# A change to a kernel

A Trainium2 kernel in Tile. Each change is traced through the code before it is run; then its result is given, and at the end why.

## The inputs

From the reference program:

~~~python
D_MODEL = 1024
BATCH = 1
SEQ = 256
DEPTH = 2
N_MIXERS = 2
N_HEADS = 8
HEAD_DIM = D_MODEL // N_HEADS
ATTN_WIDTH = N_HEADS * HEAD_DIM
BLOCK = 256
TOPK_BLOCKS = 3
QUERY_CHUNK = 32
CONV_WIDTH = 3
D_FF = int(math.ceil((8 * D_MODEL / 3) / 256) * 256)
N_ATTN_LAYERS = (DEPTH + 1) // 2
N_CONV_LAYERS = DEPTH // 2
EPS = 1e-6
kernel_name = "hybrid_moba_shortconv_adaln"
_drawn_inputs = setup_inputs
def setup_inputs(seed: int = 0) -> dict:
    key = jax.random.key(seed)
    ks = jax.random.split(key, 16)
    f32 = jnp.float32
    nrm = lambda k, shape, s: (jax.random.normal(k, shape, f32) * s)
    return {
        "x": nrm(ks[0], (BATCH, SEQ, D_MODEL), 1.0),
        "c": nrm(ks[1], (BATCH, D_MODEL), 1.0),
        "w_ada": nrm(ks[2], (DEPTH, D_MODEL, 6 * D_MODEL), 0.5 * D_MODEL ** -0.5),
        "b_ada": nrm(ks[3], (DEPTH, 6 * D_MODEL), 0.02),
        "norm_mix": 1.0 + nrm(ks[4], (DEPTH, D_MODEL), 0.02),
        "norm_ffn": 1.0 + nrm(ks[5], (DEPTH, D_MODEL), 0.02),
        "w_qkv": nrm(ks[6], (N_ATTN_LAYERS, D_MODEL, 3 * ATTN_WIDTH), D_MODEL ** -0.5),
        "w_o": nrm(ks[7], (N_ATTN_LAYERS, ATTN_WIDTH, D_MODEL), ATTN_WIDTH ** -0.5),
        "q_gain": 1.0 + nrm(ks[8], (N_ATTN_LAYERS, HEAD_DIM), 0.02),
        "k_gain": 1.0 + nrm(ks[9], (N_ATTN_LAYERS, HEAD_DIM), 0.02),
        "w_in": nrm(ks[10], (N_CONV_LAYERS, D_MODEL, 3 * D_MODEL), D_MODEL ** -0.5),
        "conv_w": nrm(ks[11], (N_CONV_LAYERS, CONV_WIDTH, D_MODEL), CONV_WIDTH ** -0.5),
        "w_out": nrm(ks[12], (N_CONV_LAYERS, D_MODEL, D_MODEL), D_MODEL ** -0.5),
        "w_gate_up": nrm(ks[13], (DEPTH, D_MODEL, 2 * D_FF), D_MODEL ** -0.5),
        "w_down": nrm(ks[14], (DEPTH, D_FF, D_MODEL), D_FF ** -0.5),
    }
def setup_inputs(seed=0):
    import zlib
    import numpy as np
    out = dict(_drawn_inputs(seed))
    spreads = {}
    factors = {'norm_mix': 4.619, 'norm_ffn': 6.491, 'q_gain': 8.0, 'k_gain': 8.0}
    for name, (base, spread) in spreads.items():
        noise = np.random.default_rng([zlib.crc32(name.encode()), seed]).standard_normal(out[name].shape)
        drawn = base * np.exp(spread * noise) if base else spread * noise
        out[name] = __import__('jax').numpy.asarray(drawn.astype(out[name].dtype))
    for name, factor in factors.items():
        out[name] = (out[name] * factor).astype(out[name].dtype)
    return out
~~~

## The kernel

This version passes the check below.

~~~python
from contextlib import ExitStack
import concourse.bass as bass
import concourse.tile as tile
from concourse import mybir
from concourse._compat import with_exitstack
from concourse.masks import make_identity
F32 = mybir.dt.float32
F32R = mybir.dt.float32r
BF16 = mybir.dt.bfloat16
AF = mybir.ActivationFunctionType
ALU = mybir.AluOpType
AX = mybir.AxisListType
P = 128
S = 256
D = 1024
KD = D // P
H = 8
HD = 128
DEPTH = 2
D_FF = 2816
KF = D_FF // P
CW = 256
EPS = 1e-6
MASKED = -1e30
SH_M, SC_M, G_M, SH_F, SC_F, G_F = range(6)
@with_exitstack
def trunk_kernel(ctx: ExitStack, tc: tile.TileContext, x, c, w_ada, b_ada, norm_mix, norm_ffn, w_qkv, w_o,
                 q_gain, k_gain, w_in, conv_w, w_out, w_gate_up, w_down, out):
    nc = tc.nc
    const = ctx.enter_context(tc.tile_pool(name="const", bufs=1))
    wpool = ctx.enter_context(tc.tile_pool(name="wpool", bufs=1))
    act = ctx.enter_context(tc.tile_pool(name="act", bufs=1))
    tmp = ctx.enter_context(tc.tile_pool(name="tmp", bufs=2))
    psum = ctx.enter_context(tc.tile_pool(name="psum", bufs=1, space=bass.MemoryType.PSUM))
    def ps_gemm(name):
        return psum.tile([P, 2, CW], F32, tag="gemm", name=name, bufs=4)
    def ps_misc(name):
        return psum.tile([P, 512], F32, tag="misc", name=name, bufs=2)
    def ps_alt2(name):
        return psum.tile([P, 2, CW], F32, tag="alt", name=name, bufs=2)
    def ps_alt(name):
        return psum.tile([P, 512], F32, tag="alt", name=name, bufs=2)
    crow = const.tile([KD, P], F32, name="crow")
    nc.sync.dma_start(crow, c[0].rearrange("(j p) -> j p", p=P))
    ident = const.tile([P, P], F32, name="ident")
    make_identity(nc, ident)
    one = const.tile([P, 1], F32, name="one")
    nc.vector.memset(one, 1.0)
    one_b = const.tile([P, 1], BF16, name="one_b")
    nc.vector.memset(one_b, 1.0)
    inv_d = const.tile([P, 1], F32, name="inv_d")
    nc.vector.memset(inv_d, 1.0 / D)
    eps = const.tile([P, 1], F32, name="eps")
    nc.vector.memset(eps, EPS)
    causal = const.tile([P, P], F32, name="causal")
    nc.gpsimd.memset(causal, 0.0)
    nc.gpsimd.affine_select(out=causal, in_=causal, pattern=[[-1, P]], compare_op=ALU.is_ge, fill=MASKED, base=0,
                            channel_multiplier=1)
    mask_r = const.tile([P, P], F32R, name="mask_r")
    ident_r = const.tile([P, P], F32R, name="ident_r")
    def columns(rows, n, name):
        dst = const.tile([P, n], F32, name=name)
        ps = ps_misc(name + "_ps")
        nc.tensor.transpose(ps[:, :n], rows[:n], ident[:n, :n])
        nc.vector.tensor_copy(dst, ps[:, :n])
        return dst
    c_ps = ps_misc("c_ps")
    nc.tensor.transpose(c_ps[:, :KD], crow, ident[:KD, :KD])
    sc = const.tile([P, KD], F32, name="sc")
    nc.scalar.activation(sc, c_ps[:, :KD], AF.Silu)
    def load(src, nk, ncol, name):
        wf = wpool.tile([P, 8, CW], F32, tag="wf", name=name, bufs=5)
        flat = wf.rearrange("p k c -> p (k c)")[:, :nk * ncol].rearrange("p (k c) -> p k c", c=ncol)
        nc.sync.dma_start(flat, src.rearrange("(k p) c -> p k c", p=P))
        return flat
    def prep(src, nk, name):
        wf = load(src, nk, CW, "wf_" + name)
        wh = wpool.tile([P, 8, CW], F32R, tag="wh", name="wh_" + name, bufs=3)
        wl = wpool.tile([P, 8, CW], F32R, tag="wl", name="wl_" + name, bufs=3)
        split_w(wf, wh, wl, nk)
        return wh, wl
    def split_w(wf, wh, wl, nk):
        half = nk // 2
        for a, b in ((0, half), (half, nk)):
            nc.scalar.activation(wh[:, a:b], wf[:, a:b], AF.Copy)
            nc.vector.tensor_sub(wl[:, a:b], wf[:, a:b], wh[:, a:b].bitcast(F32))
    mod = const.tile([P, DEPTH * 48], F32, name="mod")
    acc_of = {}
    def ada_piece(l, part, i):
        w = load(w_ada[l, i * 256:(i + 1) * 256, part * D:(part + 1) * D], 2, D, f"wa_{l}_{part}_{i}")
        if i == 0:
            acc_of[l, part] = tmp.tile([P, D], F32, tag="acc", name=f"acc_{l}_{part}", bufs=1)
        acc = acc_of[l, part]
        for kk in range(2):
            k = 2 * i + kk
            if k == 0:
                nc.vector.tensor_scalar(acc, w[:, kk], sc[:, k:k + 1], None, op0=ALU.mult)
            else:
                nc.vector.scalar_tensor_tensor(acc, w[:, kk], sc[:, k:k + 1], acc, op0=ALU.mult, op1=ALU.add)
        if i == 3:
            ps = ps_misc(f"mod_ps_{l}_{part}")
            parts = [tmp.tile([P, D], BF16, tag=f"part{n}", name=f"part{n}_{l}_{part}", bufs=1) for n in range(3)]
            for n, p in enumerate(parts):
                if n < 2:
                    nc.scalar.activation(p, acc, AF.Copy)
                    nc.vector.tensor_sub(acc if n == 0 else parts[2], acc, p)
            for j in range(KD):
                for n, p in enumerate(parts):
                    nc.tensor.matmul(ps[:, j:j + 1], p[:, j * P:(j + 1) * P], one_b, start=n == 0, stop=n == 2)
            col = l * 48 + part * KD
            nc.vector.tensor_add(mod[:, col:col + KD], ps[:, :KD], b_cols[:, col:col + KD])
            if part in (SC_M, SC_F):
                g = v_cols[:, (0 if part == SC_M else 16) + l * KD:][:, :KD]
                nc.vector.scalar_tensor_tensor(mod[:, col:col + KD], mod[:, col:col + KD], 1.0, g,
                                               op0=ALU.add, op1=ALU.mult)
    def mcol(l, part, k):
        i = l * 48 + part * KD + k
        return mod[:, i:i + 1]
    def ada_block(part, b):
        return load(w_ada[0, :, part * D + b * CW:][:, :CW], KD, CW, f"wa0_{part}_{b}")
    first = ada_block(SC_M, 0)
    brow = const.tile([DEPTH * 48, P], F32, name="brow")
    nc.sync.dma_start(brow, b_ada.rearrange("l (j p) -> (l j) p", p=P))
    vrow = const.tile([58, P], F32, name="vrow")
    nc.sync.dma_start(vrow[0:16], norm_mix.rearrange("l (j p) -> (l j) p", p=P))
    nc.sync.dma_start(vrow[16:32], norm_ffn.rearrange("l (j p) -> (l j) p", p=P))
    nc.sync.dma_start(vrow[32:56], conv_w[0].rearrange("w (j p) -> (w j) p", p=P))
    nc.sync.dma_start(vrow[56:57], q_gain)
    nc.sync.dma_start(vrow[57:58], k_gain)
    x_flat = act.tile([P, KD * (S + 2)], F32, tag="zh", name="x_tok")
    x_tok = x_flat[:, :2 * D].rearrange("p (t d) -> p t d", d=D)
    nc.sync.dma_start(x_tok, x[0].rearrange("(t p) d -> p t d", p=P))
    nc.vector.tensor_copy(mask_r, causal)
    nc.vector.tensor_copy(ident_r, ident)
    b_cols = columns(brow, DEPTH * 48, "b_cols")
    v_cols = columns(vrow, 58, "v_cols")
    qg = const.tile([P, 1], F32, name="qg")
    nc.vector.tensor_scalar(qg, v_cols[:, 56:57], HD ** -0.5, None, op0=ALU.mult)
    kg = v_cols[:, 57:58]
    def conv_col(j, k):
        return v_cols[:, 32 + j * KD + k:][:, :1]
    chunks = []
    def add(key, src, nk=KD):
        chunks.append(("w", key, src, nk))
    def ada(l, part):
        return [("a", l, part, i) for i in range(4)]
    def mix(adas, ws, skip=0):
        done = 0
        for i, w in enumerate(ws):
            chunks.append(w)
            want = (len(adas) * max(i + 1 - skip, 0)) // (len(ws) - skip)
            chunks.extend(adas[done:want])
            done = want
    def w(key, src, nk=KD):
        return ("w", key, src, nk)
    qkv = []
    for n, t in ((1, "k"), (2, "v")):
        for j in range(4):
            qkv.append(w((t, j), w_qkv[0][:, n * D + j * CW:][:, :CW]))
    mix(ada(0, G_M) + ada(0, SC_F), qkv)
    mix(ada(0, SH_F), [w(("o", j), w_o[0][:, j * CW:][:, :CW]) for j in range(4)])
    def ffn_chunks(l):
        gu, dn = [], []
        for j in range(KF // 2):
            gu.append(w(("g", l, j), w_gate_up[l][:, j * CW:][:, :CW]))
            gu.append(w(("u", l, j), w_gate_up[l][:, D_FF + j * CW:][:, :CW]))
        for j in range(4):
            for i, (a, n) in enumerate(((0, 8), (8, 8), (16, 6))):
                dn.append(w(("d", l, j, i), w_down[l][a * P:(a + n) * P, j * CW:(j + 1) * CW], n))
        return gu, dn
    gu, dn = ffn_chunks(0)
    mix(ada(0, G_F) + ada(1, SH_M) + ada(1, SC_M), gu, 4)
    mix(ada(1, G_M), dn)
    cin = []
    for j in range(4):
        for n, t in ((1, "cg"), (2, "cu"), (0, "cb")):
            cin.append(w((t, j), w_in[0][:, n * D + j * CW:][:, :CW]))
    mix(ada(1, SC_F), cin, 4)
    mix(ada(1, SH_F), [w(("co", j), w_out[0][:, j * CW:][:, :CW]) for j in range(4)])
    gu, dn = ffn_chunks(1)
    mix(ada(1, G_F), gu, 4)
    mix([], dn)
    ready = {}
    pos = [0]
    order = [i for i, ch in enumerate(chunks) if ch[0] == "w"]
    place = {chunks[i][1]: n for n, i in enumerate(order)}
    AHEAD = 2
    def produce(upto):
        while pos[0] < len(chunks) and pos[0] <= upto:
            ch = chunks[pos[0]]
            if ch[0] == "a":
                ada_piece(*ch[1:])
            else:
                ready[ch[1]] = prep(ch[2], ch[3], "_".join(map(str, ch[1])))
            pos[0] += 1
    def get(key):
        n = place[key]
        produce(order[min(n + AHEAD, len(order) - 1)])
        return ready.pop(key)
    def mm3(ps, lhs, rhs, first, last):
        (ah, al), (bh, bl) = lhs, rhs
        nc.tensor.matmul(ps, ah, bh, start=first, stop=False, skip_group_check=True)
        nc.tensor.matmul(ps, ah, bl, start=False, stop=False, skip_group_check=True)
        nc.tensor.matmul(ps, al, bh, start=False, stop=last, skip_group_check=True)
    def feat_gemm(parts, xs, nk):
        xh, xl = xs
        for k in range(nk):
            for ps, (wh, wl) in parts:
                for o in range(2):
                    cs = slice(o * P, (o + 1) * P)
                    mm3(ps[:, o], (wh[:, k, cs], wl[:, k, cs]), (xh[:, k], xl[:, k]),
                        k == 0 and o == 0, k == nk - 1)
    def tok_gemm(parts, xs, nk):
        xh, xl = xs
        for k in range(nk):
            for ps, (wh, wl) in parts:
                for t in range(2):
                    ts = slice(t * P, (t + 1) * P)
                    mm3(ps[:, t], (xh[:, k, ts], xl[:, k, ts]), (wh[:, k], wl[:, k]),
                        k == 0 and t == 0, k == nk - 1)
    def new_pair(tag, name, nk):
        return (act.tile([P, nk, S], F32R, tag=tag + "h", name=name + "h"),
                act.tile([P, nk, S], F32R, tag=tag + "l", name=name + "l"))
    RAW = KD * (S + 2)
    def wide_pair(name):
        flat = [act.tile([P, RAW], F32R, tag="z" + p, name=name + p) for p in "hl"]
        return (tuple(f[:, :KD * S].rearrange("p (k s) -> p k s", s=S) for f in flat),
                tuple(f.rearrange("p (k s) -> p k s", s=S + 2) for f in flat))
    def raw_in(pair):
        flat = [t.rearrange("p k s -> p (k s)") for t in pair]
        return tuple(f[:, KF * S - RAW:].rearrange("p (k s) -> p k s", s=S + 2) for f in flat)
    xT = act.tile([P, KD, S], F32, name="xT")
    def rstd_rows(r, name):
        ps = ps_misc(name)
        for t in range(2):
            nc.tensor.transpose(ps[:, t * P:(t + 1) * P], r[:, t:t + 1].to_broadcast([P, P]), ident)
        return ps[:, :S]
    def modulated_tile(hs, l, sh, scl, rows, k, name):
        t = tmp.tile([P, S], F32, tag="t", name="t_" + name, bufs=3)
        nc.vector.scalar_tensor_tensor(t, xT[:, k], mcol(l, scl, k), rows, op0=ALU.mult, op1=ALU.mult)
        nc.scalar.activation(hs[0][:, k], t, AF.Identity, bias=mcol(l, sh, k))
        nc.vector.scalar_tensor_tensor(hs[1][:, k], t, mcol(l, sh, k), hs[0][:, k].bitcast(F32),
                                       op0=ALU.add, op1=ALU.subtract)
    def modulated(l, sh, scl, rows, name):
        hs = new_pair("h", name, KD)
        for k in range(KD):
            modulated_tile(hs, l, sh, scl, rows, k, f"{name}_{k}")
        return hs
    class Norm:
        def __init__(self, name, l, sh, scl, raw):
            self.name, self.n, self.l, self.sh, self.scl, self.raw = name, 0, l, sh, scl, raw
        def take(self, k):
            sq = tmp.tile([P, S], F32, tag="sq", name=f"sq_{self.name}_{k}", bufs=2)
            nc.scalar.activation(sq, xT[:, k], AF.Square)
            if self.n == 0:
                self.sum = sq
            elif self.n == 1:
                s = tmp.tile([P, S], F32, tag="ssum", name=f"ss_{self.name}_{k}", bufs=1)
                nc.gpsimd.tensor_tensor(s, self.sum, sq, op=ALU.add)
                self.sum = s
            elif self.n < KD - 1:
                nc.gpsimd.tensor_tensor(self.sum, self.sum, sq, op=ALU.add)
            else:
                self.last = sq
            self.n += 1
            rh, rl = self.raw
            a = mcol(self.l, self.scl, k)
            nc.scalar.activation(rh[:, k, :S], xT[:, k], AF.Copy, scale=a)
            nc.vector.scalar_tensor_tensor(rl[:, k, :S], xT[:, k], a, rh[:, k, :S].bitcast(F32), op0=ALU.mult,
                                           op1=ALU.subtract)
            if k == 5:
                i = self.l * 48 + self.sh * KD
                sh = mod[:, i:i + KD].unsqueeze(2).to_broadcast([P, KD, 2])
                nc.scalar.activation(rh[:, :, S:], sh, AF.Copy)
                nc.vector.tensor_sub(rl[:, :, S:], sh, rh[:, :, S:].bitcast(F32))
        def rstd(self):
            ps = ps_misc("ms_" + self.name)
            for t in range(2):
                ts = slice(t * P, (t + 1) * P)
                nc.tensor.matmul(ps[:, t:t + 1], self.sum[:, ts], inv_d, start=True, stop=False)
                nc.tensor.matmul(ps[:, t:t + 1], self.last[:, ts], inv_d, start=False, stop=True)
            sd = tmp.tile([P, 2], F32, tag="sd", name="sd_" + self.name)
            r = tmp.tile([P, 2], F32, tag="rs", name="rs_" + self.name)
            with tc.high_priority(400):
                nc.scalar.activation(sd, ps[:, :2], AF.Sqrt, bias=eps)
                nc.vector.reciprocal(r, sd)
            self.r = r
        def rows(self):
            rows = tmp.tile([P, S], F32, tag="rrow", name="rrow_" + self.name, bufs=1)
            rr = rstd_rows(self.r, "rr_" + self.name)
            with tc.high_priority(400):
                nc.scalar.activation(rows, rr, AF.Copy)
            return rows
    def residual(ps, l, gate, k):
        nc.vector.scalar_tensor_tensor(xT[:, k], ps, mcol(l, gate, k), xT[:, k], op0=ALU.mult, op1=ALU.add)
    def out_proj(keys, xs, l, gate, done):
        groups = [[0, 1], [2], [3]] if len(keys[0]) == 1 else [[j] for j in range(4)]
        for js in groups:
            pss = {(j, o): psum.tile([P, S], F32, tag="gemm", name=f"op_{keys[j][0][0][0]}_{l}_{j}_{o}", bufs=4)
                   for j in js for o in range(2)}
            base = 0
            total = sum(nk for _, nk in keys[0])
            for i, (_, nk) in enumerate(keys[0]):
                ws = {j: get(keys[j][i][0]) for j in js}
                tiles = [(j, o, k) for j in js for o in range(2) for k in range(nk)]
                if js[0] == 0:
                    tiles.sort(key=lambda t: t[2])
                for j, o, k in tiles:
                    wh, wl = ws[j]
                    cs = slice(o * P, (o + 1) * P)
                    mm3(pss[j, o], (wh[:, k, cs], wl[:, k, cs]), (xs[0][:, base + k], xs[1][:, base + k]),
                        base + k == 0, base + k == total - 1)
                base += nk
            for (j, o), ps in pss.items():
                residual(ps, l, gate, 2 * j + o)
                done(2 * j + o)
    def split(dst, k, src, name, psum_src=False):
        nc.scalar.activation(dst[0][:, k], src, AF.Copy)
        nc.vector.tensor_sub(dst[1][:, k], src, dst[0][:, k].bitcast(F32))
    def raw_gemm(keys, norm, name):
        raw = norm.raw
        pss = [[psum.tile([P, S + 2], F32, tag="gemm", name=f"raw_{name}_{i}{o}", bufs=4) for o in range(2)]
               for i in range(2)]
        ws = [get(k) for k in keys]
        for k in range(KD):
            if k == 2:
                norm.rstd()
            if k == 4:
                rows = norm.rows()
                with tc.high_priority(400):
                    hs = modulated(norm.l, norm.sh, norm.scl, rows, name)
            for ps, (wh, wl) in zip(pss, ws):
                for o in range(2):
                    cs = slice(o * P, (o + 1) * P)
                    mm3(ps[o], (wh[:, k, cs], wl[:, k, cs]), (raw[0][:, k], raw[1][:, k]), k == 0, k == KD - 1)
        res = []
        for i, tag in enumerate("sa"):
            y = tmp.tile([P, 2, S], F32, tag=tag, name=f"rawy_{name}_{i}")
            b = tmp.tile([P, 2], F32, tag="rawb", name=f"rawb_{name}_{i}")
            for o in range(2):
                nc.vector.tensor_copy(b[:, o:o + 1], pss[i][o][:, S:S + 1])
                nc.vector.tensor_mul(y[:, o], pss[i][o][:, :S], rows)
            res.append((y, b))
        return res[0], res[1], hs
    def ffn(l, norm, av, done):
        for j in range(KF // 2):
            if j == 0:
                (s, bs), (a, ba), hs = raw_gemm([("g", l, j), ("u", l, j)], norm, f"f{l}")
                for o in range(2):
                    nc.scalar.activation(s[:, o], s[:, o], AF.Silu, bias=bs[:, o:o + 1])
                    nc.vector.scalar_tensor_tensor(a[:, o], a[:, o], ba[:, o:o + 1], s[:, o], op0=ALU.add,
                                                   op1=ALU.mult)
            else:
                new = ps_alt2 if j == 1 else ps_gemm
                pg, pu = new(f"pg_{l}_{j}"), new(f"pu_{l}_{j}")
                feat_gemm([(pg, get(("g", l, j)))], hs, KD)
                feat_gemm([(pu, get(("u", l, j)))], hs, KD)
                s = tmp.tile([P, 2, S], F32, tag="s", name=f"s_{l}_{j}")
                nc.scalar.activation(s, pg, AF.Silu)
                a = tmp.tile([P, 2, S], F32, tag="a", name=f"a_{l}_{j}")
                nc.vector.tensor_mul(a, s, pu)
            split(av, slice(2 * j, 2 * j + 2), a, f"{l}_{j}")
        out_proj([[(("d", l, j, i), n) for i, n in enumerate((8, 8, 6))] for j in range(4)], av, l, G_F, done)
    def mod_block(ps, part, b):
        col = part * KD + 2 * b
        m = mod[:, col:col + 2]
        nc.vector.tensor_add(m, ps, b_cols[:, col:col + 2])
        if part == SC_M:
            nc.vector.scalar_tensor_tensor(m, m, 1.0, v_cols[:, 2 * b:2 * b + 2], op0=ALU.add, op1=ALU.mult)
    def on_vector(part, b, w):
        acc = tmp.tile([P, 2, P], F32, tag="t", name=f"acc_{part}_{b}", bufs=3)
        for k in range(KD):
            for o in range(2):
                wo = w[:, k, o * P:(o + 1) * P]
                if k == 0:
                    nc.vector.tensor_scalar(acc[:, o], wo, sc[:, k:k + 1], None, op0=ALU.mult)
                else:
                    nc.vector.scalar_tensor_tensor(acc[:, o], wo, sc[:, k:k + 1], acc[:, o], op0=ALU.mult, op1=ALU.add)
        ps = ps_misc(f"mod_ps_{part}_{b}")
        for o in range(2):
            nc.tensor.matmul(ps[:, o:o + 1], acc[:, o], one, start=True, stop=True)
        mod_block(ps[:, :2], part, b)
    def on_tensor(part, b, w):
        ps = ps_alt(f"mod_ps_{part}_{b}")
        for k in range(KD):
            nc.tensor.matmul(ps[:, :CW], sc[:, k:k + 1].to_broadcast([P, P]), w[:, k], start=k == 0, stop=k == KD - 1)
        cols = tmp.tile([P, 2], F32, tag="mx", name=f"cols_{part}_{b}")
        for o in range(2):
            diag = tmp.tile([P, P], F32, tag="sqh", name=f"diag_{part}_{b}_{o}")
            nc.vector.scalar_tensor_tensor(diag, ps[:, o * P:(o + 1) * P], 1.0, ident, op0=ALU.mult, op1=ALU.mult,
                                           accum_out=cols[:, o:o + 1])
        mod_block(cols, part, b)
    def x_features(b):
        ps = ps_alt(f"xT_ps_{b}")
        for kk in range(2):
            for t in range(2):
                nc.tensor.transpose(ps[:, kk * S + t * P:][:, :P], x_tok[:, t, (2 * b + kk) * P:][:, :P], ident)
        nc.scalar.activation(xT[:, 2 * b:2 * b + 2], ps.rearrange("p (k s) -> p k s", s=S), AF.Copy)
    hs = new_pair("h", "m0", KD)
    pqs = [ps_gemm(f"pq_{j}") for j in range(4)]
    on_tensor(SC_M, 0, first)
    ssq = const.tile([P, 2], F32, name="ssq0")
    for t in range(2):
        sq = tmp.tile([P, D], F32, tag="acc", name=f"sq0_{t}", bufs=1)
        nc.scalar.activation(sq, x_tok[:, t], AF.Square, accum_out=ssq[:, t:t + 1])
    std = const.tile([P, 2], F32, name="std0")
    nc.scalar.activation(std, ssq, AF.Sqrt, bias=eps, scale=1.0 / D)
    rstd0 = const.tile([P, 2], F32, name="rstd0")
    nc.vector.reciprocal(rstd0, std)
    x_features(0)
    rows0 = rstd_rows(rstd0, "rr_0")
    on_tensor(SH_M, 0, ada_block(SH_M, 0))
    for b in range(4):
        wf = load(w_qkv[0][b * CW:(b + 1) * CW, 0:D], 2, D, f"wf_q_{b}")
        wh = wpool.tile([P, 8, CW], F32R, tag="wh", name=f"wh_q_{b}", bufs=3)
        wl = wpool.tile([P, 8, CW], F32R, tag="wl", name=f"wl_q_{b}", bufs=3)
        for kk in range(2):
            modulated_tile(hs, 0, SH_M, SC_M, rows0, 2 * b + kk, f"m0_{2 * b + kk}")
        split_w(wf.rearrange("p k (j c) -> p (k j) c", c=CW), wh, wl, 8)
        for kk in range(2):
            k = 2 * b + kk
            for j in range(4):
                for t in range(2):
                    ts = slice(t * P, (t + 1) * P)
                    mm3(pqs[j][:, t], (hs[0][:, k, ts], hs[1][:, k, ts]), (wh[:, 4 * kk + j], wl[:, 4 * kk + j]),
                        k == 0 and t == 0, k == KD - 1)
            if kk == 0 and b < 3:
                x_features(b + 1)
                on_vector(SC_M, b + 1, ada_block(SC_M, b + 1))
                on_tensor(SH_M, b + 1, ada_block(SH_M, b + 1))
    qT = act.tile([P, 2, H, S], F32, tag="ah", name="qkT")
    vp = act.tile([P, 2 * D + H * 3 * P], F32, tag="al", name="vp")
    v_sb = vp[:, :2 * D].rearrange("p (t d) -> p t d", d=D)
    probs = vp[:, 2 * D:].rearrange("p (h s) -> p h s", s=3 * P)
    rq = const.tile([P, 4, 2, 2], F32, name="rq")
    def tok_rstd(dst, src, name):
        ss = tmp.tile([P, 4], F32, tag="ss", name="ss_" + name)
        for t in range(2):
            for h in range(2):
                sq = tmp.tile([P, HD], F32, tag="sqh", name=f"sqh_{name}_{t}{h}")
                nc.scalar.activation(sq, src[:, t, h * HD:(h + 1) * HD], AF.Square,
                                     accum_out=ss[:, 2 * t + h:2 * t + h + 1])
        sd = tmp.tile([P, 4], F32, tag="sd4", name="sd_" + name)
        nc.scalar.activation(sd, ss, AF.Sqrt, bias=eps, scale=1.0 / HD)
        nc.vector.reciprocal(dst, sd)
    def to_features(n, j, src):
        name = f"{n}_{j}"
        tk = tmp.tile([P, 2, CW], F32, tag="s", name="tk_" + name)
        if n == 0:
            tok_rstd(rq[:, j].rearrange("p t h -> p (t h)"), src, name)
            nc.scalar.activation(tk, src, AF.Copy)
        else:
            rk = tmp.tile([P, 4], F32, tag="rk", name="rk_" + name)
            tok_rstd(rk, src, name)
            for t in range(2):
                for h in range(2):
                    cs = slice(h * HD, (h + 1) * HD)
                    nc.vector.tensor_scalar(tk[:, t, cs], src[:, t, cs], rk[:, 2 * t + h:2 * t + h + 1], None,
                                            op0=ALU.mult)
        pt = ps_misc("pt_" + name)
        for h in range(2):
            for t in range(2):
                nc.tensor.transpose(pt[:, h * S + t * P:][:, :P], tk[:, t, h * HD:(h + 1) * HD], ident)
        nc.scalar.activation(qT[:, n, 2 * j:2 * j + 2], pt.rearrange("p (h s) -> p h s", s=S), AF.Copy,
                             scale=kg if n else qg)
    def softmax(h):
        q, k = qT[:, 0, h], qT[:, 1, h]
        ps = ps_alt(f"s_{h}")
        nc.tensor.matmul(ps[:, 0:P], q[:, 0:P], k[:, 0:P], start=True, stop=False, skip_group_check=True)
        nc.tensor.matmul(ps[:, P:3 * P], q[:, P:S], k, start=False, stop=False, skip_group_check=True)
        nc.tensor.matmul(ps[:, 0:P], ident_r, mask_r, start=False, stop=True, skip_group_check=True)
        nc.tensor.matmul(ps[:, 2 * P:3 * P], ident_r, mask_r, start=False, stop=True, skip_group_check=True)
        mx = tmp.tile([P, 2], F32, tag="mx", name=f"mx_{h}")
        nb = tmp.tile([P, 2], F32, tag="nb", name=f"nb_{h}")
        sums = tmp.tile([P, 2], F32, tag="sums", name=f"sums_{h}")
        rs = tmp.tile([P, 2], F32, tag="rsm", name=f"rsm_{h}")
        pr = tmp.tile([P, 3 * P], F32, tag="a", name=f"pr_{h}")
        spans = (slice(0, P), slice(P, 3 * P))
        for t, sp in enumerate(spans):
            nc.vector.reduce_max(mx[:, t:t + 1], ps[:, sp], axis=AX.X)
        r = rq[:, h // 2, :, h % 2]
        nc.vector.scalar_tensor_tensor(nb, mx, -1.0, r, op0=ALU.mult, op1=ALU.mult)
        for t, sp in enumerate(spans):
            nc.scalar.activation(pr[:, sp], ps[:, sp], AF.Exp, bias=nb[:, t:t + 1], scale=r[:, t:t + 1],
                                 accum_out=sums[:, t:t + 1])
        nc.vector.reciprocal(rs, sums)
        for t, sp in enumerate(spans):
            nc.vector.tensor_scalar(pr[:, sp], pr[:, sp], rs[:, t:t + 1], None, op0=ALU.mult)
        pt = ps_misc(f"prt_{h}")
        for i in range(3):
            nc.tensor.transpose(pt[:, i * P:(i + 1) * P], pr[:, i * P:(i + 1) * P], ident)
        nc.scalar.activation(probs[:, h], pt[:, :3 * P], AF.Copy)
    for j in range(4):
        to_features(0, j, pqs[j])
    for j in range(4):
        pk = ps_gemm(f"pk_{j}")
        tok_gemm([(pk, get(("k", j)))], hs, KD)
        to_features(1, j, pk)
        for h in (2 * j, 2 * j + 1):
            softmax(h)
    ov, _ = wide_pair("ov")
    for j in range(4):
        pv = ps_gemm(f"pv_{j}")
        tok_gemm([(pv, get(("v", j)))], hs, KD)
        nc.scalar.activation(v_sb[:, :, j * CW:(j + 1) * CW], pv, AF.Copy)
        for h in (2 * j, 2 * j + 1):
            po = ps_misc(f"po_{h}")
            cs = slice(h * HD, (h + 1) * HD)
            nc.tensor.matmul(po[:, :S], v_sb[:, 0, cs], probs[:, h, :S], start=True, stop=False)
            nc.tensor.matmul(po[:, P:S], v_sb[:, 1, cs], probs[:, h, S:], start=False, stop=True)
            split(ov, h, po[:, :S], f"o{h}")
    av = new_pair("a", "a0", KF)
    n0 = Norm("n0", 0, SH_F, SC_F, raw_in(av))
    out_proj([[(("o", j), KD)] for j in range(4)], ov, 0, G_M, n0.take)
    zv, zraw = wide_pair("zv")
    n1 = Norm("n1", 1, SH_M, SC_M, zraw)
    ffn(0, n0, av, n1.take)
    ups = [act.tile([P, 2, S + 2], F32, tag=f"up{i}", name=f"up{i}") for i in range(2)]
    for u in ups:
        nc.vector.memset(u[:, :, 0:2], 0.0)
    for j in range(4):
        up = ups[j % 2]
        if j == 0:
            (cg, bc), (cu, bu), hs = raw_gemm([("cg", j), ("cu", j)], n1, "m1")
            for o in range(2):
                nc.scalar.activation(cg[:, o], cg[:, o], AF.Identity, bias=bc[:, o:o + 1])
                nc.vector.scalar_tensor_tensor(up[:, o, 2:], cu[:, o], bu[:, o:o + 1], cg[:, o], op0=ALU.add,
                                               op1=ALU.mult)
        else:
            pc, pu = ps_gemm(f"pc_{j}"), ps_gemm(f"pu_{j}")
            feat_gemm([(pc, get(("cg", j)))], hs, KD)
            feat_gemm([(pu, get(("cu", j)))], hs, KD)
            cg = tmp.tile([P, 2, S], F32, tag="s", name=f"cg_{j}")
            nc.scalar.activation(cg, pc, AF.Copy)
            with tc.high_priority(400):
                nc.vector.tensor_mul(up[:, :, 2:], cg, pu)
        pb = ps_alt2(f"pb_{j}")
        feat_gemm([(pb, get(("cb", j)))], hs, KD)
        y = tmp.tile([P, 2, S], F32, tag="a", name=f"y_{j}")
        with tc.high_priority(400):
            for o in range(2):
                k = 2 * j + o
                nc.scalar.activation(y[:, o], up[:, o, 0:S], AF.Copy, scale=conv_col(0, k))
            for i in (1, 2):
                for o in range(2):
                    nc.vector.scalar_tensor_tensor(y[:, o], up[:, o, i:i + S], conv_col(i, 2 * j + o), y[:, o],
                                                   op0=ALU.mult, op1=ALU.add)
        z = tmp.tile([P, 2, S], F32, tag="s", name=f"z_{j}")
        with tc.high_priority(400):
            nc.vector.tensor_mul(z, y, pb)
            split(zv, slice(2 * j, 2 * j + 2), z, f"z{j}")
    av = new_pair("a", "a1", KF)
    n2 = Norm("n2", 1, SH_F, SC_F, raw_in(av))
    out_proj([[(("co", j), KD)] for j in range(4)], zv, 1, G_M, n2.take)
    of = out[0].rearrange("(t p) d -> p t d", p=P)
    o_sb = {}
    def store(k):
        ps = ps_misc(f"out_ps_{k}")
        for t in range(2):
            nc.tensor.transpose(ps[:, t * P:(t + 1) * P], xT[:, k, t * P:(t + 1) * P], ident)
        j, o = divmod(k, 2)
        if o == 0:
            o_sb[j] = tmp.tile([P, 2, 2 * P], F32, tag="s", name=f"osb_{j}")
        nc.scalar.activation(o_sb[j][:, :, o * P:(o + 1) * P], ps[:, :S].rearrange("p (t f) -> p t f", t=2), AF.Copy)
        if j == 3:
            nc.sync.dma_start(of[:, :, k * P:(k + 1) * P], o_sb[j][:, :, o * P:(o + 1) * P])
        elif o == 1:
            nc.sync.dma_start(of[:, :, j * 2 * P:(j + 1) * 2 * P], o_sb[j])
    ffn(1, n2, av, store)
_INS = ["x", "c", "w_ada", "b_ada", "norm_mix", "norm_ffn", "w_qkv", "w_o", "q_gain", "k_gain", "w_in", "conv_w",
        "w_out", "w_gate_up", "w_down"]
_OUTS = [((1, S, D), "float32")]
def kernel(**inputs):
    import numpy as _np
    import concourse.bacc as _bacc
    import concourse.tile as _tile
    from concourse import mybir as _mybir
    from concourse.bass_utils import run_bass_kernel_spmd as _run
    nc = _bacc.Bacc("TRN2", target_bir_lowering=False, num_devices=1)
    arrays, args = {}, []
    for name in _INS:
        a = _np.ascontiguousarray(inputs[name])
        arrays[f"in_{name}_dram"] = a
        args.append(nc.dram_tensor(f"in_{name}_dram", a.shape, _mybir.dt.from_np(a.dtype), kind="ExternalInput").ap())
    for i, (shape, dtype) in enumerate(_OUTS):
        dt = _mybir.dt.from_np(_np.dtype(dtype))
        args.append(nc.dram_tensor(f"out_{i}_dram", shape, dt, kind="ExternalOutput").ap())
    with _tile.TileContext(nc) as tc:
        trunk_kernel(tc, *args)
    r = _run(nc, [arrays], core_ids=[0])
    return r.results[0]["out_0_dram"]
~~~

## The check

Each version is built for the chip and then run in the instruction-level simulator with its race detector on. The run must end, and the outputs must be finite and agree with the reference within bounds. A version can fail by a data race, a semaphore race, a deadlock, NaN or inf, wrong values, a read of memory that it has not written, or a refusal by the build. The simulator fills memory that was never written with NaN and refuses most reads of bytes that still belong to an earlier tile. Tile gives a tile its slot at its first write; tiles of one tag take their slots in the order in which the code first writes them, while other ready work may be reordered; a deadlock over slots is found when the kernel is built.

## Change 1, to the kernel above

~~~diff
--- before.py
+++ after.py
@@ -86,6 +86,7 @@
             nc.vector.tensor_sub(wl[:, a:b], wf[:, a:b], wh[:, a:b].bitcast(F32))
     mod = const.tile([P, DEPTH * 48], F32, name="mod")
     acc_of = {}
+    late, gets = [], [0]
     def ada_piece(l, part, i):
         w = load(w_ada[l, i * 256:(i + 1) * 256, part * D:(part + 1) * D], 2, D, f"wa_{l}_{part}_{i}")
         if i == 0:
@@ -98,21 +99,26 @@
             else:
                 nc.vector.scalar_tensor_tensor(acc, w[:, kk], sc[:, k:k + 1], acc, op0=ALU.mult, op1=ALU.add)
         if i == 3:
-            ps = ps_misc(f"mod_ps_{l}_{part}")
             parts = [tmp.tile([P, D], BF16, tag=f"part{n}", name=f"part{n}_{l}_{part}", bufs=1) for n in range(3)]
             for n, p in enumerate(parts):
                 if n < 2:
                     nc.scalar.activation(p, acc, AF.Copy)
                     nc.vector.tensor_sub(acc if n == 0 else parts[2], acc, p)
-            for j in range(KD):
-                for n, p in enumerate(parts):
-                    nc.tensor.matmul(ps[:, j:j + 1], p[:, j * P:(j + 1) * P], one_b, start=n == 0, stop=n == 2)
-            col = l * 48 + part * KD
-            nc.vector.tensor_add(mod[:, col:col + KD], ps[:, :KD], b_cols[:, col:col + KD])
-            if part in (SC_M, SC_F):
-                g = v_cols[:, (0 if part == SC_M else 16) + l * KD:][:, :KD]
-                nc.vector.scalar_tensor_tensor(mod[:, col:col + KD], mod[:, col:col + KD], 1.0, g,
-                                               op0=ALU.add, op1=ALU.mult)
+            late.append((gets[0], l, part, parts))
+    def ada_end(l, part, parts):
+        ps = ps_misc(f"mod_ps_{l}_{part}")
+        for j in range(KD):
+            for n, p in enumerate(parts):
+                nc.tensor.matmul(ps[:, j:j + 1], p[:, j * P:(j + 1) * P], one_b, start=n == 0, stop=n == 2)
+        col = l * 48 + part * KD
+        nc.vector.tensor_add(mod[:, col:col + KD], ps[:, :KD], b_cols[:, col:col + KD])
+        if part in (SC_M, SC_F):
+            g = v_cols[:, (0 if part == SC_M else 16) + l * KD:][:, :KD]
+            nc.vector.scalar_tensor_tensor(mod[:, col:col + KD], mod[:, col:col + KD], 1.0, g,
+                                           op0=ALU.add, op1=ALU.mult)
+    def ada_ends(age=0):
+        while late and gets[0] - late[0][0] >= age:
+            ada_end(*late.pop(0)[1:])
     def mcol(l, part, k):
         i = l * 48 + part * KD + k
         return mod[:, i:i + 1]
@@ -170,13 +176,12 @@
         return gu, dn
     gu, dn = ffn_chunks(0)
     mix(ada(0, G_F) + ada(1, SH_M) + ada(1, SC_M), gu, 4)
-    mix(ada(1, G_M), dn)
+    mix(ada(1, G_M) + ada(1, SC_F), dn)
     cin = []
     for j in range(4):
         for n, t in ((1, "cg"), (2, "cu"), (0, "cb")):
             cin.append(w((t, j), w_in[0][:, n * D + j * CW:][:, :CW]))
-    mix(ada(1, SC_F), cin, 4)
-    mix(ada(1, SH_F), [w(("co", j), w_out[0][:, j * CW:][:, :CW]) for j in range(4)])
+    mix(ada(1, SH_F), cin + [w(("co", j), w_out[0][:, j * CW:][:, :CW]) for j in range(4)], 4)
     gu, dn = ffn_chunks(1)
     mix(ada(1, G_F), gu, 4)
     mix([], dn)
@@ -195,6 +200,8 @@
             pos[0] += 1
     def get(key):
         n = place[key]
+        ada_ends(1)
+        gets[0] += 1
         produce(order[min(n + AHEAD, len(order) - 1)])
         return ready.pop(key)
     def mm3(ps, lhs, rhs, first, last):
@@ -269,6 +276,7 @@
             nc.vector.scalar_tensor_tensor(rl[:, k, :S], xT[:, k], a, rh[:, k, :S].bitcast(F32), op0=ALU.mult,
                                            op1=ALU.subtract)
             if k == 5:
+                ada_ends()
                 i = self.l * 48 + self.sh * KD
                 sh = mod[:, i:i + KD].unsqueeze(2).to_broadcast([P, KD, 2])
                 nc.scalar.activation(rh[:, :, S:], sh, AF.Copy)
@@ -319,6 +327,7 @@
         nc.vector.tensor_sub(dst[1][:, k], src, dst[0][:, k].bitcast(F32))
     def raw_gemm(keys, norm, name):
         raw = norm.raw
+        ada_ends()
         pss = [[psum.tile([P, S + 2], F32, tag="gemm", name=f"raw_{name}_{i}{o}", bufs=4) for o in range(2)]
                for i in range(2)]
         ws = [get(k) for k in keys]
~~~

### Trace

1. The diff, hunk by hunk.
 - A list `late` and a counter `gets` are added.
 - `ada_piece` at `i == 3` keeps the three bf16 parts (tags part0 to part2, bufs=1) and appends them to `late`. `ada_end` now holds the `ps_misc` tile (tag misc, 2 banks), the 24 matmuls and the `mod` write. `ada_ends(age)` pops from the front.
 - The chunk lists move: `ada(1, SC_F)` goes into layer 0's `dn`, and `ada(1, SH_F)` is spread over `cin` plus the four `co` chunks with skip 4.
 - `get` calls `ada_ends(1)` and then increments `gets`.
 - `Norm.take` at k == 5 and the top of `raw_gemm` call `ada_ends()` with age 0.

2. Names and unpacking. `late.append((gets[0], l, part, parts))` gives four fields, and `ada_end(*late.pop(0)[1:])` passes l, part and parts. `b_cols` and `v_cols` are assigned later in the function but before the first `get`, which is `("k", 0)`. Only list elements are mutated, so no closure rebinding arises.

3. Numbering. Weight chunks get n = 0..7 for k and v, 8..11 for o, 12..33 for gu of layer 0, 34..45 for dn, 46..57 for cin, 58..61 for co, 62..83 for gu of layer 1 and 84..95 for its dn. Consumption follows the same order: `raw_gemm` takes g then u, conv takes cg, cu, cb, and `out_proj` takes j by j. Get n produces through chunk n+2, so pieces placed after weight i are traced in get i-1. An entry made in get n carries the value n+1. At the start of get n+1 its age is 0; at the start of get n+2 its age is 1 and it is ended.

4. Question: does each `mod` column get written, in trace order, before its first reader? First trips:
 - G_M of layer 0: its fourth piece follows weight 3, is traced in get 2 and ended at get 4. Its first reader is the residual after gets 8 and 9.
 - SC_F of layer 0: it follows weight 7, is traced in get 6 and ended at the start of get 8. `n0.take(0)` comes after gets 8 and 9.
 - SH_F of layer 0: it follows weight 11 and is traced in get 10. Its reader is `n0.take(5)`, in the group j = 2, right after get 10. The age rule would only end it at get 12, but `ada_ends()` stands before `sh = mod[:, i:i + KD]`, so that line supplies the write. Later `modulated` reads the same columns.

5. Middle trips. In gu the want is 12*(i+1-4)//18, reaching 4, 8 and 12 at i = 9, 15 and 21, that is after weights 21, 27 and 33. They are traced in gets 20, 26 and 32 and ended at gets 22, 28 and 34. G_F of layer 0 is first read by the residual after get 36. SH_M of layer 1 is read at `n1.take(5)`, after get 42. SC_M of layer 1 is read at `n1.take(0)`, after get 36, while its end was traced at get 34.

6. The moved pieces. In `dn` the want is 8*(i+1)//12, running 0,1,2,2,3,4,4,5,6,6,7,8. G_M of layer 1 completes after weight 39, is traced in get 38 and ended at get 40. SC_F completes after weight 45, is traced in get 44 and would age out at get 46; the call atop `raw_gemm` for "m1" ends it just before. Both are read only in the conv `out_proj`, from get 58 on. The want never rises by more than one per weight.

7. SH_F of layer 1 has the narrowest margin. Over 16 weights with skip 4 the want is 4*(i-3)//12, rising at i = 6, 9, 12 and 15. The fourth piece follows weight 61 (co 3), and get 60 produces through weight 62, so it is included. Get 60 belongs to the group [2], after which the residuals and takes for k = 4 and 5 run. `n2.take(5)` calls `ada_ends()` before reading, so the write is traced first. The last modulation, G_F of layer 1, follows weight 83, is traced in get 82 and ended at get 84, ahead of its first residual after get 86. Nothing is left in `late` at the end.

8. Question: can a later `part0` be first written while the earlier one's readers are still untraced, which would put a bufs=1 slot in a circle? Pairs of (parts written, matmuls traced) are: get 2/4, 6/8, 10/take(5), 20/22, 26/28, 32/34, 38/40, 44/raw_gemm, 60/take(5), 82/84. Each new write follows the previous end. The release of each old slot therefore depends only on instructions traced before the new writer.

9. `acc` (bufs=1): its last reader is the subtraction at `i == 3`, which remains in `ada_piece`, so the next `i == 0` follows it. No reader of `acc` was deferred.

10. PSUM. Banks are 4 gemm + 2 misc + 2 alt = 8, unchanged. Is any misc tile half used across a new `ada_end`? In `raw_gemm` the flush precedes `pss`, and rstd and rows come later with no `get` between. In the value loop `get` precedes `po`. `store` contains no `get`. In `out_proj` a `get` at i = 1 or 2 can fall inside an open gemm group, but the mod matmuls write a misc bank, so their `start` clears has_written bits in another bank only; the Trainium skill's PSUM page limits that clearing to the written bank and quadrants. Columns within mod_ps are finished one after another, start to stop, so clearing bits loses no partial sum.

11. Engine cycles. In `raw_gemm` the second `get` produces a fourth `wh` while 3 slots exist, so that cast waits for the raw matmuls. Could the deferred mod matmuls wait behind that cast? Their inputs were traced in earlier gets: for "m1" the parts belong to get 44, before weight 46's cast, which needs weight 43's slot, whose matmuls are traced before get 44. Weights 46 to 49 carry no ada pieces because of skip 4, so nothing new enters that window.

12. Operands. The bf16 parts against `one_b` into fp32 PSUM and the vector adds keep their shapes; no tile is added or widened. Arithmetic per modulation is the same, only later.

13. Weighing. No read precedes its write, and no `part` or `acc` slot waits on a later reader. The riskiest new access is the read of SH_F at `take(5)` one get after its pieces finish; `ada_ends()` directly above `i = self.l * 48 + self.sh * KD` closes it. The forecast is a pass.

Verdict before the run: it passes the check (chance of passing: 93 in 100).

### Result

The version passed the check.

## Why change 1 passed

A near version read memory that it had not written, or went out of bounds:

~~~text
RuntimeError: Attempt to read data for sbuf tensor mod_96 (id: 16) accessed memory that's uninitialized
~~~

From that version to this one:

~~~diff
--- before.py
+++ after.py
@@ -177,11 +177,10 @@
     gu, dn = ffn_chunks(0)
     mix(ada(0, G_F) + ada(1, SH_M) + ada(1, SC_M), gu, 4)
-    mix(ada(1, G_M), dn)
+    mix(ada(1, G_M) + ada(1, SC_F), dn)
     cin = []
     for j in range(4):
         for n, t in ((1, "cg"), (2, "cu"), (0, "cb")):
             cin.append(w((t, j), w_in[0][:, n * D + j * CW:][:, :CW]))
-    mix(ada(1, SC_F), cin, 4)
-    mix(ada(1, SH_F), [w(("co", j), w_out[0][:, j * CW:][:, :CW]) for j in range(4)])
+    mix(ada(1, SH_F), cin + [w(("co", j), w_out[0][:, j * CW:][:, :CW]) for j in range(4)], 4)
     gu, dn = ffn_chunks(1)
     mix(ada(1, G_F), gu, 4)
@@ -202,5 +201,5 @@
     def get(key):
         n = place[key]
-        ada_ends(3)
+        ada_ends(1)
         gets[0] += 1
         produce(order[min(n + AHEAD, len(order) - 1)])
~~~

The riskiest point is a `mod` column whose write is now traced later than before. Each `get` stamps entries after its increment, so parts made in get n are ended by `ada_ends(1)` at get n+2.

Layer 0's SC_F is tight. Its last piece follows weight 7 and is traced in get 6. It is ended at the start of get 8, before `n0.take(0)`, which follows get 9. The near version's `ada_ends(3)` would end it only at get 10. `a = mcol(self.l, self.scl, k)` would then read columns 32 to 35 with no earlier write, matching the message on `mod_96`. That this is the first unwritten read is likely; the message names no column.

With its chunk order, layer 1's SC_F (last piece after weight 57, traced in get 56) would also end only at get 60, while `n2.take(0)` follows get 59. Age 1 alone would end it at get 58 (not run). Moving SC_F into `dn` adds margin.

SH_F is nearer still in both layers: traced in get 10 or 60 and read at `take(5)` with no further `get`. The `ada_ends()` before `i = self.l * 48 + self.sh * KD` supplies that write. The deciding rule, from the code and the message, is that each column's write must be traced before its first reader.

The trace in hindsight. The forecast was right. Steps 4 to 7 decided it, by comparing the `get` at which each column is ended with its first reader; step 4's SC_F entry, ended at get 8 and read after get 9, is where the near version would break. Step 6 is false in "Both are read only in the conv `out_proj`": layer 1's SC_F is read again by `modulated` in `raw_gemm` of `ffn(1, n2, av, store)`, after gets 62 and 63, which changes no ordering. Step 13 is false in "one get after its pieces finish": as steps 4 and 7 count it, `take(5)` follows the same `get`, 10 or 60, in which the last piece is traced, with no `get` between; the flush it names closes that gap all the same. The other numbers recount correctly. The pass settles the doubts of steps 8 and 11 about slots and engine cycles for the build and simulator; nothing was run on a chip.

To carry over. When a deferred write is flushed by an age counted in calls, work out for each value the call that flushes it and the last call before its first reader, including readers that have no call between.
